# A change to a kernel

A Trainium2 kernel in raw Bass. Each change is traced through the code before it is run; then its result is given, and at the end why.

## The inputs

From the reference program:

~~~python
D_MODEL = 2048
BATCH = 1
SEQ = 256
DEPTH = 2
SB_HEADS = 8
SB_HEAD_DIM = 128
SB_WIDTH = SB_HEADS * SB_HEAD_DIM
GLA_HEADS = 4
GLA_KEY_DIM = 128
GLA_VAL_DIM = 256
GLA_KEY_WIDTH = GLA_HEADS * GLA_KEY_DIM
GLA_VAL_WIDTH = GLA_HEADS * GLA_VAL_DIM
GLA_GATE_RANK = 16
GLA_GATE_NORM = 16.0
GLA_CHUNK = 64
MLA_HEADS = 16
MLA_Q_RANK = 512
MLA_KV_RANK = 512
MLA_NOPE_DIM = 128
MLA_ROPE_DIM = 64
MLA_V_DIM = 128
MLA_WIDTH = MLA_HEADS * MLA_V_DIM
ROPE_THETA = 10000.0
Q_BLOCK = 128
NORM_EPS = 1e-6
EVEN_SIZES = (SB_WIDTH, SB_WIDTH, SB_WIDTH, SB_WIDTH,
              GLA_KEY_WIDTH, GLA_KEY_WIDTH, GLA_VAL_WIDTH, GLA_VAL_WIDTH, GLA_GATE_RANK)
EVEN_IN = sum(EVEN_SIZES)
EVEN_MIX = SB_WIDTH + GLA_VAL_WIDTH
ODD_SIZES = (MLA_Q_RANK, MLA_KV_RANK, MLA_ROPE_DIM, MLA_WIDTH)
ODD_IN = sum(ODD_SIZES)
N_EVEN = (DEPTH + 1) // 2
N_ODD = DEPTH // 2
kernel_name = 'hybrid_stickbreak_gla_mla_trunk'
_drawn_inputs = setup_inputs
def setup_inputs(seed: int = 0) -> dict:
    key = jax.random.key(seed)
    ks = jax.random.split(key, 20)
    f32 = jnp.float32
    def dense(k, shape, fan_in):
        return jax.random.normal(k, shape, f32) * (fan_in ** -0.5)
    def gain(k, shape):
        return 1.0 + 0.02 * jax.random.normal(k, shape, f32)
    x = jax.random.normal(ks[0], (BATCH, SEQ, D_MODEL), f32)
    offset = jax.random.randint(ks[1], (BATCH, 1), 0, 1024, dtype=jnp.int32)
    positions = jnp.arange(SEQ, dtype=jnp.int32)[None, :] + offset
    return {
        'x': x,
        'positions': positions,
        'ln_even': gain(ks[2], (N_EVEN, D_MODEL)),
        'w_in_even': dense(ks[3], (N_EVEN, D_MODEL, EVEN_IN), D_MODEL),
        'gla_alpha_up': dense(ks[4], (N_EVEN, GLA_GATE_RANK, GLA_KEY_WIDTH), GLA_GATE_RANK),
        'gla_alpha_bias': 0.1 * jax.random.normal(ks[5], (N_EVEN, GLA_KEY_WIDTH), f32),
        'gla_norm': gain(ks[6], (N_EVEN, GLA_VAL_DIM)),
        'w_out_even': dense(ks[7], (N_EVEN, EVEN_MIX, D_MODEL), EVEN_MIX),
        'ln_odd': gain(ks[8], (N_ODD, D_MODEL)),
        'w_in_odd': dense(ks[9], (N_ODD, D_MODEL, ODD_IN), D_MODEL),
        'q_norm': gain(ks[10], (N_ODD, MLA_Q_RANK)),
        'w_q_up': dense(ks[11], (N_ODD, MLA_Q_RANK, MLA_HEADS * (MLA_NOPE_DIM + MLA_ROPE_DIM)), MLA_Q_RANK),
        'kv_norm': gain(ks[12], (N_ODD, MLA_KV_RANK)),
        'w_kv_up': dense(ks[13], (N_ODD, MLA_KV_RANK, MLA_HEADS * (MLA_NOPE_DIM + MLA_V_DIM)), MLA_KV_RANK),
        'w_out_odd': dense(ks[14], (N_ODD, MLA_WIDTH, D_MODEL), MLA_WIDTH),
        'final_norm': gain(ks[15], (D_MODEL,)),
    }
def setup_inputs(seed=0):
    import zlib
    import numpy as np
    out = dict(_drawn_inputs(seed))
    spreads = {}
    factors = {'ln_even': 3.121,
     'gla_alpha_bias': 3.44,
     'gla_norm': 7.119,
     'ln_odd': 8.0,
     'q_norm': 8.0,
     'kv_norm': 8.0,
     'final_norm': 2.743}
    for name, (base, spread) in spreads.items():
        noise = np.random.default_rng([zlib.crc32(name.encode()), seed]).standard_normal(out[name].shape)
        drawn = base * np.exp(spread * noise) if base else spread * noise
        out[name] = jnp.asarray(drawn.astype(out[name].dtype))
    for name, factor in factors.items():
        out[name] = (out[name] * factor).astype(out[name].dtype)
    return out
~~~

## The kernel

This version passes the check below. Parts that the changes do not touch are left out, as marked.

~~~python
from contextlib import ExitStack
import numpy as np
import concourse.bass as bass
from concourse import mybir
from concourse.alu_op_type import AluOpType as ALU
ACT = mybir.ActivationFunctionType
F32 = mybir.dt.float32
F32R = mybir.dt.float32r
I32 = mybir.dt.int32
P = 128
D = 2048
T = 2
KT = D // P
# ... lines 14 to 21 left out
GR = 16
ROPE = 64
QH = DH + ROPE
LAT = 512
# ... lines 26 to 39 left out
O_KR, O_GATE = 2 * LAT, 2 * LAT + ROPE
B_GQK, B_SBQK, B_MIX, B_OUT0, B_LAT, B_GATE, B_MLA, B_OUT1 = 0, 2, 6, 14, 18, 20, 24, 28
C_GQK, C_SBQK, C_MIX, C_OUT0, C_LAT, C_GATE, C_MLA = 0, 2, 6, 14, 18, 20, 24
C_OUT1 = C_MLA + 2 * PAIRS
# ... lines 44 to 55 left out
def pieces_through(c, part="even"):
    if part == "up":
        return c * 2 + (NP * B_MLA - 2 * C_MLA + 2)
    b0 = {"even": B_GQK - C_GQK, "gate": B_GATE - C_GATE, "out": B_OUT1 - C_OUT1}[part]
    return c * NP + (NP * b0 + NP)
# ... lines 61 to 68 left out
def build(nc, x, positions, ln_even, w_in_even, gla_alpha_up, gla_alpha_bias, gla_norm, w_out_even,
# ... lines 70 to 76 left out
    with ExitStack() as ctx:
        def sb(name, shape, dt=F32):
            return ctx.enter_context(nc.sbuf_tensor(name, shape, dt))
        def sem(name):
            return ctx.enter_context(nc.semaphore(name))
        ps = ctx.enter_context(nc.psum_tensor("ps", [P, 8, CW], F32))
# ... lines 83 to 86 left out
        narrow_hi, narrow_lo = narrow[:, 0:KT * ROPE], narrow[:, KT * ROPE:]
        a_hi = sb("a_hi", [P, KT, T * P], F32R)
        a_lo = sb("a_lo", [P, KT, T * P], F32R)
        xs = sb("xs", [P, T, D])
        ys = sb("ys", [P, T, D])
        even = sb("even", [P, 10240])
        work = sb("work", [P, 2048 + 3584])
        qk_t = even[:, 0:4096].rearrange("p (h q) -> p h q", h=2 * SBH)
        gqk_t = even[:, 4096:6144].rearrange("p (e t n) -> p e t n", e=2, t=T)
        g_q, g_k = even[:, 4096:5120], even[:, 5120:6144]
        k_both = even[:, 9728:10240]
        vals = even[:, 6144:10240].rearrange("p (t n) -> p t n", t=T)
        kr_raw = even[:, 5120:6144]
        kr_two_parts = narrow[:, :].rearrange("p (k a n) -> p k a n", k=KT, a=2)
# ... lines 101 to 117 stand in the diff
        sq_junk = work[:, 4096:4608]
        ga_raw = work[:, 3072:3072 + KT * GR]
        ga_two_parts = narrow[:, 0:KT * 2 * GR].rearrange("p (k a n) -> p k a n", k=KT, a=2)
        ga_hi, ga_lo = ga_two_parts[:, :, 0, :], ga_two_parts[:, :, 1, :]
        g_b = work[:, 2048:3072]
        g_u = work[:, 3072:4096]
        att = work[:, 4096:5120]
        att_x = work[:, 5120:5632]
        g_bias = work[:, 4096:4608]
        alpha_raw = work[0:6 * GR, 4608:5120]
        alpha_parts = narrow[0:6 * GR, 1024:1536]
# ... lines 129 to 131 left out
        tri_r, one_r = narrow_hi[:, 768:896], narrow_hi[:, 896:1024]
        s_hi, s_lo = ([w[:, 0:512], w[:, 512:768]] for w in (narrow_hi, narrow_lo))
# ... lines 134 to 168 left out
        x_landed = [sem(f"x_landed{n}") for n in range(4 * T)]
        gains_landed, bias_landed, alpha_landed, gla_g_landed = (sem(n) for n in ("gains_landed", "bias_landed", "alpha_landed", "gla_g_landed"))
        first_gains_landed, zeros_ready = sem("first_gains_landed"), sem("zeros_ready")
        x_half_landed = [sem(f"x_half_landed{t}") for t in range(T)]
        half_landed, half_hi, half_lo, first_hi = sem("half_landed"), sem("half_hi"), sem("half_lo"), sem("first_hi")
        pos_landed, fin_landed = sem("pos_landed"), sem("fin_landed")
        raw_landed = [sem(f"raw_landed{s}") for s in range(RAW)]
        hi_ready, lo_ready, piece_used = sem("hi_ready"), sem("lo_ready"), sem("piece_used")
        evac_a, evac_d = sem("evac_a"), sem("evac_d")
        t_done, t_free_a, t_free_d = sem("t_done"), sem("t_free_a"), sem("t_free_d")
        consts, pool_seq = sem("consts"), sem("pool_seq")
        gain_done, gain_ready = sem("gain_done"), sem("gain_ready")
        sq_ready, ms_ready, rstd_ready = sem("sq_ready"), sem("ms_ready"), sem("rstd_ready")
        silu_ready = sem("silu_ready")
        res_added = sem("res_added")
        ga_landed, ga_ready, gat_done, gat_ready, u_done, u_ready = (sem(n) for n in ("ga_landed", "ga_ready", "gat_done", "gat_ready", "u_done", "u_ready"))
        alpha_hi_ready, alpha_ready = sem("alpha_hi_ready"), sem("alpha_ready")
        ua_ready, ue_ready, g_ready, b_done, b_ready = (sem(n) for n in ("ua_ready", "ue_ready", "g_ready", "b_done", "b_ready"))
        gd_ready, ge_ready, gq_ready, lev_done, lev_copied = (sem(n) for n in ("gd_ready", "ge_ready", "gq_ready", "lev_done", "lev_copied"))
        att_ready, go_done, gy_ready, gg_ready = (sem(n) for n in ("att_ready", "go_done", "gy_ready", "gg_ready"))
        k_turned, v_written, v_turned = sem("k_turned"), sem("v_written"), sem("v_turned")
        sk_ready, sz_done, sabs_ready, sexp_ready, slog_ready, ssp_ready, ssel_ready = (sem(n) for n in ("sk_ready", "sz_done", "sabs_ready", "sexp_ready", "slog_ready", "ssp_ready", "ssel_ready"))
        sarg_done, sw_ready, swm_ready, sy_done, sy_ready = (sem(n) for n in ("sarg_done", "sw_ready", "swm_ready", "sy_done", "sy_ready"))
        ones_ready, shi_ready, slo_ready = sem("ones_ready"), sem("shi_ready"), sem("slo_ready")
        ang_ready, trig_ready = sem("ang_ready"), sem("trig_ready")
# ... lines 194 to 199 stand in the diff
            sem(n) for n in ("sc_done", "sc_max", "nmx_ready", "p_ready", "rinv_ready", "my_done", "my_ready"))
        res_gained, fin_a, fin_d, out_written = (sem(n) for n in ("res_gained", "fin_a", "fin_d", "out_written"))
        HW = CW // 2
        TAIL = 3 * CW
        def tail_half(i):
            return slice(TAIL + HW * i, TAIL + HW * i + HW)
        def halves(v, L):
            w = v.rearrange("p (m a l) -> p m a l", a=2, l=L)
            return w[:, :, 0, :], w[:, :, 1, :]
        def query_raw(s):
            heads = raw[:, s, 0:PK * 2 * QH].rearrange("p (g n) -> p g n", n=QH)
# ... lines 211 to 217 left out
        def _(sp):
# ... lines 219 to 225 left out
            def x_quarter(s):
                cols = slice(CW * s, CW * s + CW)
# ... lines 228 to 248 left out
            sp.dma_start(g_bias, gla_alpha_bias.to_broadcast([P, GH * DH])).then_inc(bias_landed, 16)
            for r in range(6):
                sp.dma_start(alpha_raw[GR * r:GR * r + GR, :], gla_alpha_up[0]).then_inc(alpha_landed, 16)
            sp.dma_start(gla_g[:, :], gla_norm.to_broadcast([P, GV])).then_inc(gla_g_landed, 16)
# ... lines 253 to 278 left out
            sp.dma_start(fin_g, final_norm.rearrange("(a d) -> a d", a=1).to_broadcast([P, D])).then_inc(fin_landed, 16)
# ... lines 280 to 290 left out
        def _(pool):
# ... lines 292 to 348 left out
            for c in (C1, C2, C3):
                step(g.tensor_scalar(turn, red[:, :, :, :], c, None, ALU.mult))
                step(g.tensor_tensor(ang[:, :, :, :], ang[:, :, :, :], turn, ALU.subtract))
# ... lines 352 to 360 left out
            for lev in range(8):
                L = P >> lev
# ... lines 363 to 368 left out
                ref = b0[:, :, L - 1:L].to_broadcast([P, GH * T * P // (2 * L), L])
                g.tensor_tensor(e0, ref, b0, ALU.subtract).then_inc(gd_ready, 1)
# ... lines 371 to 375 left out
                else:
                    g.tensor_tensor(e1, b1, ref, ALU.subtract).then_inc(gd_ready, 1)
# ... lines 378 to 388 left out
            def two_heads(i, turned=False):
                for par in range(2):
                    g.tensor_copy(k_head[par], even[:, bass.ds(i * 512 + (2048 + 256 * par), 256)]).then_inc(sk_ready, 1)
# ... lines 392 to 409 left out
            for n in range(2):
                pool.wait_ge(silu_ready, 4 + n)
                pool.wait_ge(evac_a, C_MIX + 6 + 2 * n)
                for t in range(T):
                    v = ys[:, t, SBH * DH + CW * n:SBH * DH + CW * n + CW].rearrange("p (h e) -> p h e", h=2)
                    g.tensor_tensor(v, v, gla_g[:, :].unsqueeze(1).to_broadcast([P, 2, GV]), ALU.mult).then_inc(gg_ready, 1)
            inverse_root(16, 24, GV, 2 + 8)
            def add_residual(c0, n):
                pool.wait_ge(evac_a, c0 + n + 1)
# ... lines 419 to 424 left out
                step(g.tensor_tensor(ssum[:, dst:dst + 2], v[:, :, 0], v[:, :, 1], ALU.add))
            g.tensor_tensor(ident_two[:, :], ident[:, 0:ROPE], ident[:, ROPE:P], ALU.add).then_inc(consts, 1)
            pool.sem_inc(res_added, 2)
            for n in range(4):
                add_residual(C_OUT0, n)
            stream_sums(24, 2)
            inverse_root(2, 4, D, None)
            for t in range(T):
                g.tensor_copy(cos4[:, t, :, :], cos_[:, t, 0, :].unsqueeze(1).to_broadcast([P, 4, ROPE // 2]))
                g.tensor_copy(sin4[:, t, 0:2, :], sin_[:, t, 1, :].unsqueeze(1).to_broadcast([P, 2, ROPE // 2]))
                g.tensor_copy(sin4[:, t, 2:4, :], sin_[:, t, 0, :].unsqueeze(1).to_broadcast([P, 2, ROPE // 2])).then_inc(table_ready, 1)
# ... lines 436 to 442 stand in the diff
            g.tensor_tensor(m2[:, :, 0:h2], kr_tok[:, :, h2:], sin_[:, :, 0, :], ALU.mult)
            g.tensor_tensor(m2[:, :, h2:], kr_tok[:, :, 0:h2], sin_[:, :, 1, :], ALU.mult).then_inc(rope_seq, 1)
            pool.wait_ge(rope_seq, 1)
            for h in range(2):
                g.tensor_tensor(kr_two[:, :, :, h, :], m1.rearrange("p t (a c) -> p t a c", a=2), m2.rearrange("p t (a c) -> p t a c", a=2),
                                ALU.add).then_inc(kr_roped, 1)
            inverse_root(4, 8, LAT, 22)
            pool.wait_ge(rstd_ready, 4)
            for n in range(4):
                kind, t = divmod(n, T)
                part = lat[:, t, LAT * kind:LAT * kind + LAT]
                g.tensor_scalar(part, part, rstd[:, 4 + n:5 + n], None, ALU.mult).then_inc(lat_ready, 1)
            with pool.Fori(0, PAIRS) as p:
                pool.wait_ge(evac_d, p * 2 + (C_MLA + 1))
                g.tensor_tensor(q_rot, q_cos, q_sin, ALU.add).then_inc(rope_seq, 1)
# ... lines 458 to 473 left out
        def _(act):
            a = nc.scalar
            def high_part(ring, s, w):
                if w != PK * 2 * QH:
                    return a.activation(w_hi[:, ring, 0:w], raw[:, s, 0:w], ACT.Copy)
                nope, rope = query_raw(s)
                a.activation(query_nope(w_hi, ring), nope, ACT.Copy)
                a.activation(query_rope(w_hi, ring)[:, 0, :, :, :], rope[:, 0, :, :, :], ACT.Copy)
                return a.activation(query_rope(w_hi, ring)[:, 1, :, :, :], rope[:, 1, :, :, :], ACT.Copy)
            def piece(b, s, w=FULL):
                act.wait_ge(piece_used, b * NP + (s - RING + 1))
# ... lines 485 to 492 left out
            def evac(par, c, dst, scale=1.0, func=ACT.Copy, part="even"):
                act.wait_ge(piece_used, pieces_through(c, part))
                a.activation(dst, ps[:, 2 * par, :][:, 0:dst.shape[-1]], func, scale=scale).then_inc(evac_a, 1)
            def prep(us, gain=None):
                def step(s, banks=(0, 1)):
                    for bank in banks:
                        act.wait_ge(t_done, 2 * us[s] + bank + 1)
                        k = 4 * s + 2 * bank
                        if gain is None:
                            ins = a.activation(a_hi[:, k:k + 2, :], ps[:, 4 + bank, :].rearrange("p (k n) -> p k n", k=2), ACT.Copy)
                        else:
                            for kk in range(2):
                                ins = a.activation(a_hi[:, k + kk, :], ps[:, 4 + bank, 256 * kk:256 * kk + 256], ACT.Copy,
# ... lines 506 to 514 left out
            for half in range(2):
                for t in range(T):
                    cols = slice(HW * half, HW * half + HW)
# ... lines 518 to 521 left out
            a.activation(w_hi[:, 0, 0:CW], raw[:, 0, 0:CW], ACT.Copy).then_inc(half_hi, 1)
            act.wait_ge(gain_ready, 1)
            act.wait_ge(t_done, 1)
            for kk in range(2):
                a.activation(a_hi[:, kk, :], ps[:, 4, 256 * kk:256 * kk + 256], ACT.Copy,
                             scale=gain_t[:, kk:kk + 1]).then_inc(t_free_a if kk else first_hi, 1)
            act.wait_ge(raw_landed[0], 16)
            a.activation(w_hi[:, 0, CW:], raw[:, 0, CW:], ACT.Copy).then_inc(hi_ready, 1)
            x_prep(0, (1,))
            for s in range(1, RING):
# ... lines 532 to 534 left out
                a.activation(w_hi[:, s, :], raw[:, s, :], ACT.Copy).then_inc(hi_ready, 1)
            def gates_split():
                act.wait_ge(ga_landed, 16)
                a.activation(ga_hi, ga_raw.rearrange("p (k n) -> p k n", k=KT), ACT.Copy).then_inc(ga_ready, 1)
# ... lines 539 to 542 left out
            def heads_out(c):
# ... lines 544 to 546 left out
                a.activation(dst, ps[:, 4, :].rearrange("p (h q) -> p h q", h=2), ACT.Copy, scale=scale).then_inc(t_free_a, 1)
# ... lines 548 to 552 left out
            def alpha_high():
                act.wait_ge(alpha_landed, 16 * 6)
                a.activation(alpha_parts, alpha_raw, ACT.Copy).then_inc(alpha_hi_ready, 1)
# ... lines 556 to 560 left out
            for c in range(C_MIX):
# ... lines 562 to 570 left out
                evac(par, c, stg[par][:, 0, :], r0)
# ... lines 572 to 578 left out
            def two_heads(i, between=None, turned=False):
                ahead(i * 2 + B_MIX, between=between)
                evac(0, i * 2 + C_MIX, vals[:, 0, bass.ds(i * CW, CW)], r0)
                a.preload_act_table_set("natural_log_exp_and_others")
                if turned:
                    act.wait_ge(evac_d, i * 2 + (C_MIX + 1))
# ... lines 585 to 594 left out
                for par in range(2):
                    act.wait_ge(ssel_ready, i * 2 + (par + 1))
                    a.activation(s_hi[par], sp_[par], ACT.Copy).then_inc(shi_ready, 1)
# ... lines 598 to 603 left out
                evac(1, i * 2 + (C_MIX + 1), ys[:, 0, bass.ds(i * CW, CW)], r0, ACT.Silu)
                act.wait_ge(evac_d, i * 2 + (C_MIX + 2))
# ... lines 606 to 609 left out
            a.activation(tri_r, neg_tri[:, :], ACT.Copy).then_inc(ones_ready, 1)
            a.activation(one_r, neg_one[:, :], ACT.Copy).then_inc(ones_ready, 1)
# ... lines 612 to 621 left out
            def outputs(b, c, added, plans, part="even", end=False):
                for n, plan in enumerate(plans):
# ... lines 624 to 628 left out
                    evac(n % 2, c + n, stg[n % 2][:, 0, :], part=part)
            def stream_squares(n, c, added, a0):
                def fn():
                    act.wait_ge(res_added, n + 3 + added)
                    act.wait_ge(evac_d, c + n + 1)
# ... lines 634 to 647 left out
            evac(0, C_LAT, lat[:, 0, 0:CW], r1)
            def kr_weights():
                act.wait_ge(kr_landed, 16)
                a.activation(kr_hi, kr_raw.rearrange("p (k n) -> p k n", k=KT), ACT.Copy).then_inc(krw_ready, 1)
            ahead(B_LAT + 1, between={4: [kr_weights]})
            evac(1, C_LAT + 1, lat[:, 0, CW:2 * CW], r1)
            def latent_squares():
                act.wait_ge(evac_a, C_GATE)
                act.wait_ge(evac_d, C_GATE)
                for n in range(4):
                    kind, t = divmod(n, T)
                    squares(lat[:, t, CW * kind:CW * kind + CW], ssum[:, 4 + n:5 + n], sq_junk)
            def kr_taken():
                act.wait_ge(kr_done, 1)
# ... lines 662 to 673 stand in the diff
                ahead(B_GATE + n, following=UP if n == 3 else FULL, between=between)
                cols = slice(CW * n, CW * n + CW)
                evac(n % 2, C_GATE + n, ys[:, 0, cols], r1, ACT.Silu, part="gate")
                act.wait_ge(evac_d, C_GATE + n + 1)
                a.activation(ys[:, 1, cols], ys[:, 1, cols], ACT.Silu).then_inc(silu_ready, 1)
            act.wait_ge(rstd_ready, 4)
            z_prep = prep(STEPS_Z)
            def softmax(p):
                act.wait_ge(nmx_ready, p + 1)
                for t in (1, 0):
                    for h in range(2):
                        cols = (slice(0, P), slice(P, 384))[t]
# ... lines 686 to 688 left out
            def weights_out(p):
                act.wait_ge(t_done, 2 * U_LAST + 1 if p is None else p * 2 + (2 * (U_MLA - 1) + 1))
                a.activation(p_t[:, 0, :], ps[:, 4, 0:384], ACT.Copy).then_inc(t_free_a, 1)
            def turn_of(i, par, first=False, last=False):
                p = i * 2 + par
                nxt = (FULL,) * 4 if last else UP
                def up_piece(k):
                    act.wait_ge(piece_used, p * 4 + (NP * B_MLA + 4 + k - (RING - 1)))
                    s = 4 * (1 - par) + k
                    act.wait_ge(raw_landed[s], i * 16 + (16 * (B_MLA + 1) + (16 if par else 0)))
                    high_part(k, s, nxt[k]).then_inc(hi_ready, 1)
# ... lines 700 to 709 stand in the diff
                if not first:
                    weights_out(p)
                up_piece(3)
            turn_of(0, 0, first=True)
            turn_of(0, 1)
            with act.Fori(1, PAIRS // 2 - 1) as i:
                turn_of(i, 0)
                turn_of(i, 1)
            turn_of(PAIRS // 2 - 1, 0)
            turn_of(PAIRS // 2 - 1, 1, last=True)
            z_prep(0)
            softmax(PAIRS - 1)
            outputs(B_OUT1, C_OUT1, 4, (
# ... lines 723 to 725 left out
                {3: [stream_squares(2, C_OUT1, 4, 32)]}), part="out", end=True)
            for t in range(T):
# ... lines 728 to 732 left out
                for n, part in enumerate((xs[:, t, 2 * CW:3 * CW], xs[:, t, CW + HW:2 * CW])):
                    a.activation(part, part, ACT.Copy, scale=rstd[:, 8 + t:9 + t]).then_inc(fin_a, 1)
                    act.wait_ge(fin_a, 2 * t + n + 1)
                    act.dma_start(out_d[t][:, 2 * CW:3 * CW] if n == 0 else out_d[t][:, CW + HW:2 * CW], part).then_inc(out_written, 16)
        @block.vector
        def _(dve):
            v = nc.vector
            def low_part(ring, s, w):
                if w != PK * 2 * QH:
                    return v.tensor_tensor(w_lo[:, ring, 0:w], raw[:, s, 0:w], w_hi[:, ring, 0:w].bitcast(F32), ALU.subtract)
                nope, rope = query_raw(s)
                v.tensor_tensor(query_nope(w_lo, ring), nope, query_nope(w_hi, ring).bitcast(F32), ALU.subtract)
                for kk in range(PK):
                    ins = v.tensor_tensor(query_rope(w_lo, ring)[:, kk, :, :, :], rope[:, kk, :, :, :],
                                          query_rope(w_hi, ring)[:, kk, :, :, :].bitcast(F32), ALU.subtract)
# ... lines 748 to 757 left out
            def evac(par, c, dst, scale, part="even"):
                dve.wait_ge(piece_used, pieces_through(c, part))
                v.tensor_scalar(dst, ps[:, 2 * par + 1, :][:, 0:dst.shape[-1]], scale, None, ALU.mult).then_inc(evac_d, 1)
            def prep(us, gain=None):
                def step(s, banks=(0, 1)):
                    for bank in banks:
                        k = 4 * s + 2 * bank
                        dve.wait_ge(t_free_a, freed(us[s]) + bank + 1)
                        if gain is None:
                            ins = v.tensor_tensor(a_lo[:, k:k + 2, :], ps[:, 4 + bank, :].rearrange("p (k n) -> p k n", k=2),
                                                  a_hi[:, k:k + 2, :].bitcast(F32), ALU.subtract)
                        else:
                            for kk in range(2):
                                ins = v.scalar_tensor_tensor(
                                    out=a_lo[:, k + kk, :], in0=ps[:, 4 + bank, 256 * kk:256 * kk + 256],
                                    scalar=gain_t[:, gain + k + kk:gain + k + kk + 1],
                                    in1=a_hi[:, k + kk, :].bitcast(F32), op0=ALU.mult, op1=ALU.subtract)
# ... lines 775 to 781 left out
            v.tensor_tensor(w_lo[:, 0, 0:CW], raw[:, 0, 0:CW], w_hi[:, 0, 0:CW].bitcast(F32), ALU.subtract).then_inc(half_lo, 1)
# ... lines 783 to 785 left out
            v.tensor_tensor(w_lo[:, 0, CW:], raw[:, 0, CW:], w_hi[:, 0, CW:].bitcast(F32), ALU.subtract).then_inc(lo_ready, 1)
# ... lines 787 to 791 left out
            def gates_split():
# ... lines 793 to 795 left out
                v.tensor_tensor(ga_lo, ga_raw.rearrange("p (k n) -> p k n", k=KT), ga_hi.bitcast(F32), ALU.subtract).then_inc(ga_ready, 1)
            r0, r1 = rstd[:, 0:1], rstd[:, 1:2]
            def decayed(lev):
                L = P >> lev
# ... lines 800 to 815 left out
            def copied(lev):
# ... lines 817 to 821 left out
                L = P >> lev
                dve.wait_ge(consts, 9)
                dve.wait_ge(lev_done, levels_done(lev + 1))
                for t in range(T):
                    dve.wait_ge(lev_copied, levels_copied(lev) + t)
                    v.copy_predicated(att[:, 512 * t:512 * t + 512].rearrange("p (h b a l) -> p h b a l", h=GH, a=2, l=L)[:, :, :, 1, :],
                                      masks[:, lev - 1, t, :].bitcast(I32).rearrange("p (b l) -> p b l", l=L).unsqueeze(1).to_broadcast([P, GH, P // (2 * L), L]),
# ... lines 829 to 834 left out
            def alpha_low():
                rows = slice(4 * GR, 6 * GR)
                dve.wait_ge(alpha_hi_ready, 1)
                v.tensor_tensor(alpha_parts[rows, :], alpha_raw[rows, :], alpha_parts[rows, :].bitcast(F32), ALU.subtract).then_inc(alpha_ready, 1)
            def gates_taken():
# ... lines 840 to 844 left out
                v.tensor_tensor(ga_parts[2 * GR:4 * GR, :], down, ga_parts[0:2 * GR, :].bitcast(F32), ALU.subtract).then_inc(gat_ready, 1)
# ... lines 846 to 853 left out
            def log_gates():
                dve.wait_ge(ue_ready, 2)
                v.scalar_tensor_tensor(out=g_u, in0=g_u, scalar=0.0, in1=g_e2, op0=ALU.min, op1=ALU.subtract).then_inc(g_ready, 1)
# ... lines 857 to 860 left out
            for c in range(C_MIX):
# ... lines 862 to 870 left out
                evac(par, c, stg[par][:, 1, :], r1)
# ... lines 872 to 877 left out
            def two_heads(i, between=None):
                ahead(i * 2 + B_MIX, between=between)
                evac(0, i * 2 + C_MIX, vals[:, 1, bass.ds(i * CW, CW)], r1)
# ... lines 881 to 888 left out
                def keys_rest():
                    for par in range(2):
                        dve.wait_ge(shi_ready, i * 2 + (par + 1))
                        v.tensor_tensor(s_lo[par], sp_[par], s_hi[par].bitcast(F32), ALU.subtract).then_inc(slo_ready, 1)
                ahead(i * 2 + (B_MIX + 1), between={2: [keys_rest]})
                evac(1, i * 2 + (C_MIX + 1), ys[:, 1, bass.ds(i * CW, CW)], r1)
                dve.wait_ge(silu_ready, 2)
                dve.wait_ge(evac_a, C_MIX + 2)
                dve.wait_ge(silu_ready, i + 1)
                dve.wait_ge(evac_a, i * 2 + C_MIX)
# ... lines 899 to 914 left out
            def outputs(b, c, plans, part="even", end=False):
                for n, plan in enumerate(plans):
# ... lines 917 to 920 left out
                    dve.wait_ge(piece_used, pieces_through(c + n, part))
                    dst = xs[:, 1, CW * n:CW * n + CW]
                    v.tensor_tensor(dst, dst, ps[:, 2 * (n % 2) + 1, :], ALU.add).then_inc(evac_d, 1)
# ... lines 924 to 931 left out
            evac(0, C_LAT, lat[:, 1, 0:CW], r1)
            def kr_weights():
                dve.wait_ge(krw_ready, 1)
                v.tensor_tensor(kr_lo, kr_raw.rearrange("p (k n) -> p k n", k=KT), kr_hi.bitcast(F32), ALU.subtract).then_inc(krw_ready, 1)
            ahead(B_LAT + 1, between={5: [kr_weights]})
            evac(1, C_LAT + 1, lat[:, 1, CW:2 * CW], r1)
            def kr_scaled():
                dve.wait_ge(kr_back, 1)
                for t in range(T):
                    v.tensor_scalar(kr_tok[:, t, :], ps[:, 7, 256 + ROPE * t:256 + ROPE * t + ROPE], rstd[:, 2 + t:3 + t],
                                    None, ALU.mult).then_inc(kr_evac, 1)
# ... lines 943 to 950 stand in the diff
                ahead(B_GATE + n, following=UP if n == 3 else FULL, between=between)
                evac(n % 2, C_GATE + n, ys[:, 1, CW * n:CW * n + CW], r1, part="gate")
            dve.wait_ge(rstd_ready, 4)
            def weighted(i, par):
                dve.wait_ge(my_done, i * 4 + (2 * par + 2))
                for h in range(2):
                    for t in range(T):
                        y = ys[:, t, bass.ds(i * (4 * DH) + (2 * par + h) * DH, DH)]
                        v.scalar_tensor_tensor(out=y, in0=ps[:, 3, (2 * h + t) * DH:(2 * h + t + 1) * DH],
                                               scalar=rinv[:, 2 * h + t:2 * h + t + 1], in1=y,
                                               op0=ALU.mult, op1=ALU.mult).then_inc(my_ready, 1)
# ... lines 962 to 969 left out
            def masked(p):
                for t in (1, 0):
                    dve.wait_ge(sc_done, p * 2 + (2 - t))
                    v.memset(idle[:, t:t + 1], 0.0)
                    for h in range(2):
                        cols = (slice(0, P), slice(P, 384))[t]
# ... lines 976 to 978 left out
                dve.wait_ge(sc_max, p * 4 + 4)
                v.tensor_scalar(nmx[:, :], mx[:, :], -MLA_SCALE, None, ALU.mult).then_inc(nmx_ready, 1)
            def turn_of(i, par, before=None, older=None, last=False):
                p = i * 2 + par
                nxt = (FULL,) * 4 if last else UP
                def up_piece(k):
                    dve.wait_ge(hi_ready, p * 4 + (NP * B_MLA + 5 + k))
                    low_part(k, 4 * (1 - par) + k, nxt[k]).then_inc(lo_ready, 1)
                if before is not None:
                    masked(p - 1)
                if older is not None:
# ... lines 990 to 1004 stand in the diff
                up_piece(3)
            dve.wait_ge(consts, 11)
            dve.wait_ge(table_out, 2)
            turn_of(0, 0)
            turn_of(0, 1, before=(0, 0))
            with dve.Fori(1, PAIRS // 2 - 1) as i:
                turn_of(i, 0, before=(i - 1, 1), older=(i - 1, 0))
                turn_of(i, 1, before=(i, 0), older=(i - 1, 1))
            i = PAIRS // 2 - 1
            turn_of(i, 0, before=(i - 1, 1), older=(i - 1, 0))
            turn_of(i, 1, before=(i, 0), older=(i - 1, 1), last=True)
# ... lines 1016 to 1022 left out
            outputs(B_OUT1, C_OUT1, (
                {1: [lambda: z_prep(1)], 2: [lambda: weights_out(PAIRS, last=True)], 3: [lambda: z_prep(2)], 4: [last_weighted], 5: [lambda: z_prep(3)]},
                {}, {}, {}), part="out", end=True)
# ... lines 1026 to 1052 left out
        def _(pe):
            m = nc.tensor
            def project(n0, c, par, wait=True, tiles=NP, k0=0, s0=0, n=CW, before=None, close=True, opened=False):
                if wait:
                    pe.wait_ge(evac_a, c - 1)
                    pe.wait_ge(evac_d, c - 1)
                for j in range(tiles):
# ... lines 1060 to 1063 left out
                    for kk in range(PK):
# ... lines 1065 to 1067 left out
                        for t in range(T):
                            acc = ps[:, 2 * par + t, 0:n]
                            tok = slice(t * P, t * P + P)
                            m.matmul(acc, a_hi[:, k, tok], hi, start=first, stop=False)
                            m.matmul(acc, a_hi[:, k, tok], lo, start=False, stop=False)
                            ins = m.matmul(acc, a_lo[:, k, tok], hi, start=False, stop=last)
                    ins.then_inc(piece_used, 1)
# ... lines 1075 to 1103 left out
            def both_parts(out_, n, ks):
                for k in ks:
                    w = narrow[:, 2 * n * k:2 * n * k + 2 * n]
                    m.matmul(out_, w, a_hi[:, k, :], start=k == 0, stop=False)
                    ins = m.matmul(out_, w, a_lo[:, k, :], start=False, stop=k == KT - 1)
# ... lines 1109 to 1136 left out
            def opening_first():
                def products(a, w, kk):
                    for t in range(T):
                        ins = m.matmul(ps[:, t, :], a[:, kk, t * P:t * P + P], w[:, 0, kk * CW:kk * CW + CW],
                                       start=kk == 0 and a is a_hi and w is w_hi, stop=False)
# ... lines 1142 to 1144 left out
                products(a_hi, w_hi, 0)
                pe.wait_ge(half_lo, 1)
                products(a_hi, w_lo, 0)
# ... lines 1148 to 1150 left out
                products(a_hi, w_hi, 1)
                pe.wait_ge(t_free_d, 1)
                for kk in range(PK):
                    products(a_lo, w_hi, kk)
                pe.wait_ge(lo_ready, 1)
                products(a_hi, w_lo, 1).then_inc(piece_used, 1)
            def opening_piece(j):
                products = [(PK * j + kk, slice(kk * CW, kk * CW + CW), t) for kk in range(PK) for t in range(T)]
                accs = [ps[:, t, :] for t in range(T)]
                toks = [slice(t * P, t * P + P) for t in range(T)]
                pe.wait_ge(hi_ready, j + 1)
                pe.wait_ge(t_free_a, j + 1)
                for k, w, t in products:
                    m.matmul(accs[t], a_hi[:, k, toks[t]], w_hi[:, j, w], start=False, stop=False)
                pe.wait_ge(lo_ready, j + 1)
                for k, w, t in products:
                    m.matmul(accs[t], a_hi[:, k, toks[t]], w_lo[:, j, w], start=False, stop=False)
                pe.wait_ge(t_free_d, j + 1)
                for k, w, t in products:
                    ins = m.matmul(accs[t], a_lo[:, k, toks[t]], w_hi[:, j, w], start=False, stop=False)
                ins.then_inc(piece_used, 1)
            def heads_transposed(c, par, u):
                pe.wait_ge(evac_a, c + 1)
                pe.wait_ge(evac_d, c + 1)
# ... lines 1175 to 1196 left out
            def level(lev):
# ... lines 1198 to 1213 left out
                L = P >> lev
                pe.wait_ge(gq_ready, 3 * lev + 2)
                pe.wait_ge(lev_copied, levels_copied(lev))
                for h in range(GH):
                    apart = 512 + P * (GH - 1 - 2 * h)
                    o = 3072 + P * h
                    queries = work[:, o:o + 2 * apart].rearrange("p (t n) -> p t n", t=T)[:, :, 0:P].rearrange("p t (b a l) -> p t b a l", a=2, l=L)
                    ins = m.matmul(ps[:, 6 + lev % 2, :].rearrange("p (t h n) -> p t h n", t=T, h=GH)[:, :, h, :],
                                   k_both[:, P * h:P * h + P], queries[:, :, :, 1, :], start=True, stop=True)
# ... lines 1223 to 1250 left out
            def two_heads(i, before=None):
                project(i * (2 * NP) + NP * B_MIX, i * 2 + C_MIX, 0, before=before)
                pe.wait_ge(lev_copied, levels_copied(8))
                for h in range(2):
                    pe.wait_ge(sk_ready, i * 2 + (h + 1))
                    ins = m.matmul(ps[:, 6, 256 * h:256 * h + 256], k_head[h][:, 0:P], even[:, bass.ds(i * 512 + 256 * h, 256)],
                                   start=h == 0, stop=True, skip_group_check=True)
                ins.then_inc(sz_done, 1)
                for h in range(2):
                    ins = m.matmul(ps[:, 7, P * h:P * h + P], k_head[h][:, P:2 * P], even[:, bass.ds(i * 512 + (256 * h + P), P)],
                                   start=h == 0, stop=True, skip_group_check=True)
                ins.then_inc(sz_done, 1)
                def later_keys():
# ... lines 1264 to 1266 left out
                    for s in (s_hi, s_lo):
                        m.matmul(first_block_later, one_r, s[1], start=False, stop=False, skip_group_check=True)
                        for par in range(2):
                            ins = m.matmul(ps[:, 6 + par, 0:512 - 256 * par], tri_r, s[par], start=False, stop=s is s_lo, skip_group_check=True)
# ... lines 1271 to 1274 left out
                for par in range(2):
                    pe.wait_ge(sy_ready, i * 2 + (par + 1))
                    pe.wait_ge(evac_d, i * 2 + (C_MIX + 1))
# ... lines 1278 to 1285 left out
            def heads_out(t):
                for h in range(GH):
                    o = ps[:, 2 + 4 * t + h // 2, GV * (h % 2):GV * (h % 2) + GV]
                    vc = slice(SBH * DH + GV * h, SBH * DH + GV * h + GV)
# ... lines 1290 to 1301 left out
            pe.wait_ge(evac_a, C_MIX + 7)
            pe.wait_ge(evac_d, C_MIX + 7)
            heads_out(1)
            pe.wait_ge(evac_a, C_MIX + 8)
            pe.wait_ge(evac_d, C_MIX + 8)
# ... lines 1307 to 1317 left out
            def last_chunk(n0, c):
                project(n0, c, 1, tiles=NP // 2, close=False)
                for t in range(T):
                    acc = ps[:, 2 + t, :]
                    tok = slice(t * P, t * P + P)
                    for j in range(NP // 2, NP):
                        s = j % RING
                        pe.wait_ge(lo_ready, n0 + (j + 1))
                        for kk in range(PK):
                            k = PK * j + kk
                            hi, lo = w_hi[:, s, kk * CW:kk * CW + CW], w_lo[:, s, kk * CW:kk * CW + CW]
                            m.matmul(acc, a_hi[:, k, tok], hi, start=False, stop=False)
                            m.matmul(acc, a_hi[:, k, tok], lo, start=False, stop=False)
                            ins = m.matmul(acc, a_lo[:, k, tok], hi, start=False, stop=k == KT - 1)
                    ins.then_inc(tail_done, 1)
            x1_steps = steps_from(U_PREP1)
            def x1_early(j):
                if j in (2, 4, 6):
                    n = j // 2 - 1
                    pe.wait_ge(res_added, n + 3)
                    pe.wait_ge(evac_d, C_OUT0 + n + 1)
                    transpose_step(x1_steps[n], n, xs)
            out_projection(B_OUT0, C_OUT0, (prepared(steps_from(U_PREPY), ys, y_ready, first=False), None, None, x1_early))
            def x1_last(j):
                if j == 2:
                    pe.wait_ge(res_added, 6)
                    pe.wait_ge(evac_d, C_OUT0 + 4)
# ... lines 1345 to 1377 left out
            def exact(out_, hi, lo, k, first, last, skip=False):
                m.matmul(out_, hi, a_hi[:, k, :], start=first, stop=False, skip_group_check=skip)
                m.matmul(out_, lo, a_hi[:, k, :], start=False, stop=False, skip_group_check=skip)
                return m.matmul(out_, hi, a_lo[:, k, :], start=False, stop=last, skip_group_check=skip)
            def projections(i, par, outputs_before=True):
                p = i * 2 + par
                pe.wait_ge(evac_a, p * 2 + (C_MLA - 1))
                pe.wait_ge(evac_d, p * 2 + (C_MLA - 1))
                for j in range(2):
# ... lines 1387 to 1393 left out
                    ins.then_inc(piece_used, 1)
                pe.wait_ge(evac_a, p * 2 + C_MLA)
                pe.wait_ge(evac_d, p * 2 + C_MLA)
# ... lines 1397 to 1405 left out
                ins.then_inc(kt_done, 1)
                if outputs_before:
                    pe.wait_ge(my_ready, p * 4 - 4)
                for j in (2, 3):
                    for k, hi, lo in kv_piece(j):
                        for t in range(T):
                            o, tok = ps[:, 3, 256 * t:256 * t + 256], slice(P * t, P * t + P)
                            m.matmul(o, a_hi[:, k, tok], hi[:, :, DH:], start=k == 4 and t == 0, stop=False, skip_group_check=True)
                            m.matmul(o, a_hi[:, k, tok], lo[:, :, DH:], start=False, stop=False, skip_group_check=True)
                            ins = m.matmul(o, a_lo[:, k, tok], hi[:, :, DH:], start=False, stop=k == 7, skip_group_check=True)
                    ins.then_inc(piece_used, 1)
# ... lines 1417 to 1425 left out
            def values_mixed(i, par, before=freed(U_MLA)):
                p = i * 2 + par
                for h in range(2):
                    if h == 0:
                        pe.wait_ge(t_free_a, p + (before + 1))
                    else:
                        pe.wait_ge(t_free_d, p + (before + 1))
                    o = ps[:, 3, 2 * DH * h:2 * DH * h + 2 * DH]
                    vh = slice(DH * h, DH * h + DH)
                    m.matmul(o[:, 0:DH], p_t[:, h, 0:P], v_tok[par][:, 0, vh], start=True, stop=True)
                    m.matmul(o[:, DH:2 * DH], p_t[:, h, P:2 * P], v_tok[par][:, 0, vh], start=True, stop=False)
                    m.matmul(o[:, DH:2 * DH], p_t[:, h, 2 * P:3 * P], v_tok[par][:, 1, vh], start=False, stop=True).then_inc(my_done, 1)
            def scores(i, par):
                p = i * 2 + par
                pe.wait_ge(evac_a, p * 2 + (C_MLA + 1))
                pe.wait_ge(evac_d, p * 2 + (C_MLA + 2))
# ... lines 1442 to 1454 stand in the diff
                transpose_step(STEPS_Z[s], s, ys)
            def turn_of(i, par, j, first=False, last=False):
                projections(i, par, outputs_before=not first)
                weights_transposed(j, 1 - par)
                scores(i, par)
                if last:
                    z_step(0)
                pe.wait_ge(evac_a, (i * 2 + par) * 2 + (C_MLA + 2))
                values_mixed(j, 1 - par)
            projections(0, 0, outputs_before=False)
            pe.wait_ge(krl_ready, 4)
# ... lines 1466 to 1502 left out
~~~

## The check

Each version is built for the chip and then run in the instruction-level simulator with its race detector on. The run must end, and the outputs must be finite and agree with the reference within bounds. A version can fail by a data race, a semaphore race, a deadlock, NaN or inf, wrong values, a read of memory that it has not written, or a refusal by the build. The simulator fills memory that was never written with NaN and refuses most reads of bytes that still belong to an earlier tile.

## Change 1, to the kernel above

~~~diff
--- before.py
+++ after.py
@@ -101,17 +101,18 @@
         kr_hi, kr_lo = kr_two_parts[:, :, 0, :], kr_two_parts[:, :, 1, :]
         lat = even[:, 0:2048].rearrange("p (t n) -> p t n", t=T)
         fin_g = even[:, 0:2048]
-        qn_t = even[:, 5888:6400]
-        kn_t = even[:, 6400:6912]
+        qn_first, kn_first = (even[:, o:o + 256].rearrange("p (h n) -> p h n", h=2) for o in (5888, 6144))
+        qn_hi, qn_lo = (w[:, 9, :].rearrange("p (h n) -> p h n", h=2) for w in (a_hi, a_lo))
+        kn_hi, kn_lo = (w[:, 10:12, :].rearrange("p h n -> p (h n)") for w in (a_hi, a_lo))
+        qr_parts = a_hi[:, 12:14, :]
         q_cos, q_sin, q_rot = even[:, 5120:5376], even[:, 5376:5632], even[:, 6912:7168]
         rows_c, rows_s = even[:, 2304:2560], even[:, 2560:2816]
         kr_two = even[:, 2816:3072].rearrange("p (t a h n) -> p t a h n", t=T, a=2, h=2)
         v_tok = [even[:, 7424 + 512 * i:7936 + 512 * i].rearrange("p (t n) -> p t n", t=T) for i in range(2)]
         cos4 = even[:, 8448:8704].rearrange("p (t b n) -> p t b n", t=T, b=4)
         sin4 = even[:, 8704:8960].rearrange("p (t b n) -> p t b n", t=T, b=4)
-        kz_hi = narrow_hi[:, 0:2 * T * P].rearrange("p (h q) -> p h q", h=2)
+        kr_both = narrow_hi[:, 0:T * P]
         kz_lo = narrow_lo[:, 0:2 * T * P].rearrange("p (h q) -> p h q", h=2)
-        qr_hi, qr_lo = a_hi[:, 2 * LAT // P, :], a_lo[:, 2 * LAT // P, :]
         p_t = even[:, 9472:10240].rearrange("p (h q) -> p h q", h=2)
         stg = [work[:, 1024 * i:1024 * i + 1024].rearrange("p (t n) -> p t n", t=T) for i in range(2)]
         junk = work[:, 0:2048]
@@ -194,6 +195,7 @@
         kr_landed, krw_ready, kr_done, kr_out, kr_back, kr_evac, kr_roped, krt_done, krt_ready, krz_clear = (
             sem(n) for n in ("kr_landed", "krw_ready", "kr_done", "kr_out", "kr_back", "kr_evac", "kr_roped", "krt_done", "krt_ready", "krz_clear"))
         rope_seq, qr_taken, qr_ready, kt_done = (sem(n) for n in ("rope_seq", "qr_taken", "qr_ready", "kt_done"))
+        kn_hi_ready = sem("kn_hi_ready")
         lat_ready, table_ready, table_out, krl_ready = (sem(n) for n in ("lat_ready", "table_ready", "table_out", "krl_ready"))
         tail_done, tail_added, pre_ready, stat_seq, stat_ready = (sem(n) for n in ("tail_done", "tail_added", "pre_ready", "stat_seq", "stat_ready"))
         sc_done, sc_max, nmx_ready, p_ready, rinv_ready, my_done, my_ready = (
@@ -436,7 +438,6 @@
             m1, m2 = (m.rearrange("p (t n) -> p t n", t=T) for m in (rope_m1[:, 0:T * ROPE], rope_m2[:, 0:T * ROPE]))
             h2 = ROPE // 2
             pool.wait_ge(kr_done, 1)
-            g.memset(kz_hi.bitcast(F32), 0.0).then_inc(krz_clear, 1)
             g.memset(kz_lo.bitcast(F32), 0.0).then_inc(krz_clear, 1)
             pool.wait_ge(kr_evac, 2)
             g.tensor_tensor(m1, kr_tok, cos_[:, :, :, :].rearrange("p t a c -> p t (a c)"), ALU.mult)
@@ -662,12 +663,9 @@
                 a.activation(kr_t, ps[:, 7, 0:T * P], ACT.Copy).then_inc(kr_out, 1)
             def kr_turned():
                 act.wait_ge(krt_done, 1)
-                act.wait_ge(krz_clear, 2)
                 a.activation(rows_c, ps[:, 6, T * P:2 * T * P], ACT.Copy).then_inc(table_out, 1)
                 a.activation(rows_s, ps[:, 7, 0:T * P], ACT.Copy).then_inc(table_out, 1)
-                for q in range(4):
-                    rows = slice(32 * q, 32 * q + 32)
-                    a.activation(kz_hi[rows, q % 2, :], ps[rows, 6, 0:T * P], ACT.Copy).then_inc(krt_ready, 1)
+                a.activation(kr_both, ps[:, 6, 0:T * P], ACT.Copy).then_inc(krt_ready, 1)
             lat_prep = prep((U_LAT, U_LAT + 1), 32)
             plans = ({1: [latent_squares], 4: [kr_taken]}, {}, {2: [kr_turned]}, {2: [lambda: lat_prep(0)], 4: [lambda: lat_prep(1)]})
             for n, between in enumerate(plans):
@@ -700,10 +698,15 @@
                 if not first:
                     softmax(p - 1)
                 up_piece(0)
-                evac(0, p * 2 + C_MLA, qn_t, part="up")
+                act.wait_ge(piece_used, pieces_through(p * 2 + C_MLA, "up"))
+                queries = ps[:, 0, :].rearrange("p (h t n) -> p h t n", h=2, t=T)
+                a.activation(qn_hi, queries[:, :, 1, :], ACT.Copy)
+                a.activation(qn_first, queries[:, :, 0, :], ACT.Copy).then_inc(evac_a, 1)
                 up_piece(1)
                 act.wait_ge(rope_seq, p + 2)
-                a.activation(qr_hi, q_rot, ACT.Copy).then_inc(qr_taken, 1)
+                a.activation(qr_parts, q_rot.unsqueeze(1).to_broadcast([P, 2, T * P]), ACT.Copy).then_inc(qr_taken, 1)
+                act.wait_ge(kt_done, p + 1)
+                a.activation(kn_hi, ps[:, 2, :], ACT.Copy).then_inc(kn_hi_ready, 1)
                 up_piece(2)
                 act.wait_ge(piece_used, pieces_through(p * 2 + (C_MLA + 1), "up"))
                 a.activation(v_tok[par].rearrange("p t n -> p (t n)"), ps[:, 3, :], ACT.Copy).then_inc(evac_a, 1)
@@ -943,8 +946,9 @@
             def kr_rest():
                 for q in range(4):
                     rows = slice(32 * q, 32 * q + 32)
-                    dve.wait_ge(krt_ready, 4)
-                    v.tensor_tensor(kz_lo[rows, q % 2, :], ps[rows, 6, 0:T * P], kz_hi[rows, q % 2, :].bitcast(F32), ALU.subtract).then_inc(krl_ready, 1)
+                    dve.wait_ge(krt_ready, 1)
+                    dve.wait_ge(krz_clear, 1)
+                    v.tensor_tensor(kz_lo[rows, q % 2, :], ps[rows, 6, 0:T * P], kr_both[rows, :].bitcast(F32), ALU.subtract).then_inc(krl_ready, 1)
             lat_prep = prep((U_LAT, U_LAT + 1), 32)
             plans = ({}, {1: [kr_scaled]}, {4: [kr_rest]}, {2: [lambda: lat_prep(0)], 4: [lambda: lat_prep(1)]})
             for n, between in enumerate(plans):
@@ -990,15 +994,21 @@
                     dve.wait_ge(rinv_ready, p - 1)
                     weighted(*older)
                 up_piece(0)
+                dve.wait_ge(evac_a, p * 2 + (C_MLA + 1))
+                v.tensor_tensor(qn_lo, ps[:, 0, :].rearrange("p (h t n) -> p h t n", h=2, t=T)[:, :, 1, :], qn_hi.bitcast(F32), ALU.subtract)
                 dve.wait_ge(piece_used, pieces_through(p * 2 + C_MLA, "up"))
                 v.tensor_tensor(q_cos, ps[:, 1, 0:T * P], rows_c, ALU.mult)
                 v.tensor_tensor(q_sin[0:ROPE, :], ps[ROPE:P, 1, 0:T * P], rows_s[ROPE:P, :], ALU.mult)
                 v.tensor_tensor(q_sin[ROPE:P, :], ps[0:ROPE, 1, 0:T * P], rows_s[0:ROPE, :], ALU.mult).then_inc(evac_d, 1)
                 up_piece(1)
                 dve.wait_ge(qr_taken, p + 1)
-                v.tensor_tensor(qr_lo, q_rot, qr_hi.bitcast(F32), ALU.subtract).then_inc(qr_ready, 1)
-                dve.wait_ge(kt_done, p + 1)
-                v.tensor_copy(kn_t, ps[:, 2, :]).then_inc(evac_d, 1)
+                for q in range(4):
+                    own, other = slice(32 * q, 32 * q + 32), slice(32 * (q ^ 1), 32 * (q ^ 1) + 32)
+                    ins = v.tensor_tensor(qr_parts[other, q % 2, :], q_rot[own, :], qr_parts[own, q % 2, :].bitcast(F32), ALU.subtract)
+                ins.then_inc(qr_ready, 1)
+                dve.wait_ge(kn_hi_ready, p + 1)
+                v.tensor_copy(kn_first, ps[:, 2, :].rearrange("p (h t n) -> p h t n", h=2, t=T)[:, :, 0, :])
+                v.tensor_tensor(kn_lo, ps[:, 2, :], kn_hi.bitcast(F32), ALU.subtract).then_inc(evac_d, 1)
                 up_piece(2)
                 if before is not None:
                     weights_out(p)
@@ -1442,13 +1452,17 @@
                 pe.wait_ge(qr_ready, p + 1)
                 for t in (1, 0):
                     n, tok = P * (t + 1), slice(P * t, P * t + P)
-                    o = ps[:, 7 - t, 0:2 * n]
-                    m.matmul(o, qr_hi[:, tok], kz_hi[:, :, 0:n], start=True, stop=False, skip_group_check=True)
-                    m.matmul(o, qr_hi[:, tok], kz_lo[:, :, 0:n], start=False, stop=False, skip_group_check=True)
-                    m.matmul(o, qr_lo[:, tok], kz_hi[:, :, 0:n], start=False, stop=False, skip_group_check=True)
                     for h in range(2):
-                        ins = m.matmul(o[:, n * h:n * h + n], qn_t[:, 256 * h + P * t:256 * h + P * t + P], kn_t[:, 256 * h:256 * h + n],
-                                       start=False, stop=True, skip_group_check=True)
+                        o = ps[:, 7 - t, n * h:n * h + n]
+                        m.matmul(o, qr_parts[:, h, tok], kr_both[:, 0:n], start=h == 0, stop=False, skip_group_check=True)
+                        m.matmul(o, qr_parts[:, h, tok], kz_lo[:, h, 0:n], start=False, stop=False, skip_group_check=True)
+                        if t:
+                            keys_hi, keys_lo = kn_hi[:, 256 * h:256 * h + n], kn_lo[:, 256 * h:256 * h + n]
+                            m.matmul(o, qn_hi[:, h, :], keys_hi, start=False, stop=False, skip_group_check=True)
+                            m.matmul(o, qn_hi[:, h, :], keys_lo, start=False, stop=False, skip_group_check=True)
+                            ins = m.matmul(o, qn_lo[:, h, :], keys_hi, start=False, stop=True, skip_group_check=True)
+                        else:
+                            ins = m.matmul(o, qn_first[:, h, :], kn_first[:, h, :], start=False, stop=True, skip_group_check=True)
                     ins.then_inc(sc_done, 1)
             def z_step(s):
                 pe.wait_ge(my_ready, PAIRS * (s + 1))
~~~

### Trace

1. Hunks in order.
- Aliases: `qn_t`/`kn_t` are replaced by `qn_first` (even 5888:6144), `kn_first` (6144:6400), `qn_hi/lo` (row 9 of `a_hi`/`a_lo`) and `kn_hi/lo` (rows 10:12), and `qr_hi`/`qr_lo` by `qr_parts` (`a_hi` rows 12:14). `kz_hi` is replaced by `kr_both` (narrow_hi 0:256).
- New semaphore `kn_hi_ready`.
- Pool: one memset and one `krz_clear` increment go.
- Act `kr_turned`: the `krz_clear` wait goes, and one copy increments `krt_ready` once.
- Act turn: bank 0 is split into `qn_hi` and `qn_first`; `q_rot` is broadcast into `qr_parts`; `kn_hi` comes from bank 2.
- Vector `kr_rest`: waits become `krt_ready` 1 and `krz_clear` 1.
- Vector turn: `qn_lo`, four quadrant subtractions, `kn_first`, `kn_lo`.
- PE `scores`: per-head products into banks 6 and 7.

2. Setup semaphores. Pool now gives `krz_clear` 1 and Vector waits for 1. Act gives `krt_ready` 1 and Vector waits for 1. PE waits `krl_ready` 4, and the loop over q still gives 4. The removed Act wait ordered its writes after Pool's memset of `kz_hi`. That memset is gone, and the remaining one covers narrow_lo only. Does the `kr_both` write overtake PE's reads of the kr weights in `narrow`? `kr_taken` waits `kr_done` 1 on Act earlier, so it does not. Vector writes `kz_lo` after the `krz_clear` wait. These counts agree.

3. Key contents. `kr_two` has partition blocks (a, h), both h filled with the same key by the `for h in range(2)` loop on Pool. Blocks q and q^1 therefore hold equal keys. `kr_both` takes all 128 rows of bank 6, columns 0:256. `kz_lo[rows, q % 2]` gets the low part and the other head's rows stay zero.

4. `qr_parts` by hand. After the Act broadcast, both slices hold the high part.
- q=0 writes rows 32:64 of slice 0 from rows 0:32 of slice 0.
- q=1 writes rows 0:32 of slice 1 from rows 32:64 of slice 1.
- q=2 writes 96:128 of slice 0, from 64:96.
- q=3 writes 64:96 of slice 1, from 96:128.

Does a later read meet an earlier write? Reads are (block 0, slice 0), (1,1), (2,0), (3,1); writes are (1,0), (0,1), (3,0), (2,1). The sets are disjoint. Head h against `kr_both` gives own rows hi·hi plus other rows lo·hi with the same key, and `kz_lo[:, h]` adds hi·lo. This is the old three-term sum.

5. Legality of those subtractions. Both SBUF inputs start in the same quadrant (`own`), so the Vector hang condition in the Trainium skill, two SBUF inputs starting in different quadrants, is not met. The output starts in another quadrant; the existing `q_sin` lines also shift partitions between input and output. The `.bitcast(F32)` input and F32R output have the form of the old `qr_lo` line.

6. Rows 9 to 13 of `a_hi`/`a_lo`: does anyone else own them? `lat_prep` steps 0 and 1 write k = 4*s+2*bank, rows 0 to 7. The kv products end at `k == 7`. The gate projection reads all 16 rows, but Act's first `qn_hi` write waits `piece_used` at NP*B_MLA+2, past every gate piece; matmuls complete in order. At the far end, `z_prep(2)` and `z_prep(3)` rewrite rows 8 to 15 after `t_done` for their z steps, which PE issues after the last `scores`. Further aliases at lines 129 to 168 are not shown.

7. Bank 0, turn p. Act waits `pieces_through(2p+C_MLA, "up")` = NP*B_MLA+4p+2, copies `qn_hi`, then `qn_first` with `evac_a` reaching 2p+C_MLA+1. Act is strict FIFO, so the increment covers both. Vector waits exactly `p * 2 + (C_MLA + 1)` before `qn_lo`: p=0 gives C_MLA+1, p=1 gives C_MLA+3. Act and Vector reads of bank 0 are thus ordered. PE refills bank 0 in turn p+1 after both counts reach 2p+C_MLA+1; Vector's is on the last `q_sin`, behind `qn_lo`. No bank collision follows.

8. Bank 2. Act waits `kt_done` p+1, copies `kn_hi`, increments `kn_hi_ready`; Vector waits p+1, then reads bank 2 twice, and `evac_d` goes to 2p+C_MLA+2. PE waits `evac_d` p*2+C_MLA before the next keys, which is the previous turn's second increment. Act's read is covered through Vector's wait.

9. Is there a cycle? Vector now waits on Act's first evacuation. Act before it needs `softmax(p-1)`, fed by `masked(p-1)`, which Vector runs at its turn's start, and `up_piece(0)`, which needs PE only. Act's wait on `rope_seq` p+2 needs Pool, which needs Vector's first `evac_d`, already released by Act. Act's `kt_done` wait sits before `up_piece(2)`: PE needs pieces 0 to 3 of turn p, all prepared in turn p-1 (or before turn 0), and the prior turn's evacuations. The `my_ready` wait comes after `kt_done`. For the last turn only the piece widths differ. No cycle appears; the middle of PE's key code is left out.

10. Overwrites against `scores(p)`. PE runs `projections(p+1)` after `scores(p)`. `qn_hi` and `qn_first` wait on its pieces, `kn_hi` on its `kt_done`, `qr_parts` on `rope_seq`, behind Vector's `evac_d` of turn p+1. Vector's low parts follow those. Pool rewriting `q_rot` waits `evac_d` 2(p+1)+C_MLA+1, after Vector's reads of turn p. All are held.

11. Availability for PE: `evac_a` +1 covers `qn_hi`/`qn_first`, `evac_d` +2 covers `qn_lo`, `kn_hi` (through the chain), `kn_lo`, `kn_first`, and `qr_ready` covers `qr_parts`. The high half of `qr_parts` is by Act before `qr_taken`. Nothing is read unwritten.

12. PSUM flags. t=1: bank 6, heads at 0:256 and 256:512; t=0: bank 7, 0:128 and 128:256. `start=h == 0` clears the bank's bits once; head 1's first product finds clear bits on its disjoint columns and overwrites. Had head 1 used start, it would only clear a finished group anyway. `sc_done` increments once per t, as `masked` expects (+1 for t=1, +2 for t=0).

13. Indices. Old query slice 256h+128t equals (h t n); `[:, :, 1, :]` is t=1 and serves t=1 only, `[:, :, 0, :]` serves t=0. Keys for t=1 are all 256 of head h, row 10+h of `a_hi`; for t=0 the first 128. The three-term split has the precision the projections rely on. Each matmul pairs F32R with F32R or F32 with F32. One extra semaphore and no new SBUF are used.

14. Weighing. No count, region or flag fails. The riskiest access is `kn_hi` in rows 10:12, read by Vector and PE and rewritten each turn; `act.wait_ge(kt_done, p + 1)` with PE's `evac_d` wait closes it. What remains is an unseen alias of the upper rows. The forecast is a pass.

Verdict before the run: it passes the check (chance of passing: 87 in 100).

### Result

The version passed the check.

## Why change 1 passed

A near version failed with a data race:

~~~text
PsumBankConflict: PSUM bank conflict (core 0): DVE READ(ps) and the earlier Activation READ(ps) both use PSUM bank 0, partitions 0-31, and nothing orders them: the earlier instruction is Activation instruction #373 and engine DVE is only synchronized with Activation instructions through #372.
Prior Instruction I-2142 : ACT Activation out=[dt.float32@even_set+5888:[[10240, 128], [1, 256]]] in=[dt.float32@ps_set:[[4096, 128], [256, 2], [1, 128]], 0, 1, 0] func=ActivationFunctionType.Copy  update:S[evac_a]++1
[cut]
~~~

From that version to this one:

~~~diff
--- before.py
+++ after.py
@@ -196,5 +196,5 @@
             sem(n) for n in ("kr_landed", "krw_ready", "kr_done", "kr_out", "kr_back", "kr_evac", "kr_roped", "krt_done", "krt_ready", "krz_clear"))
         rope_seq, qr_taken, qr_ready, kt_done = (sem(n) for n in ("rope_seq", "qr_taken", "qr_ready", "kt_done"))
-        qn_hi_ready, kn_hi_ready = sem("qn_hi_ready"), sem("kn_hi_ready")
+        kn_hi_ready = sem("kn_hi_ready")
         lat_ready, table_ready, table_out, krl_ready = (sem(n) for n in ("lat_ready", "table_ready", "table_out", "krl_ready"))
         tail_done, tail_added, pre_ready, stat_seq, stat_ready = (sem(n) for n in ("tail_done", "tail_added", "pre_ready", "stat_seq", "stat_ready"))
@@ -701,5 +701,5 @@
                 act.wait_ge(piece_used, pieces_through(p * 2 + C_MLA, "up"))
                 queries = ps[:, 0, :].rearrange("p (h t n) -> p h t n", h=2, t=T)
-                a.activation(qn_hi, queries[:, :, 1, :], ACT.Copy).then_inc(qn_hi_ready, 1)
+                a.activation(qn_hi, queries[:, :, 1, :], ACT.Copy)
                 a.activation(qn_first, queries[:, :, 0, :], ACT.Copy).then_inc(evac_a, 1)
                 up_piece(1)
@@ -995,5 +995,5 @@
                     weighted(*older)
                 up_piece(0)
-                dve.wait_ge(qn_hi_ready, p + 1)
+                dve.wait_ge(evac_a, p * 2 + (C_MLA + 1))
                 v.tensor_tensor(qn_lo, ps[:, 0, :].rearrange("p (h t n) -> p h t n", h=2, t=T)[:, :, 1, :], qn_hi.bitcast(F32), ALU.subtract)
                 dve.wait_ge(piece_used, pieces_through(p * 2 + C_MLA, "up"))
@@ -1007,7 +1007,6 @@
                     ins = v.tensor_tensor(qr_parts[other, q % 2, :], q_rot[own, :], qr_parts[own, q % 2, :].bitcast(F32), ALU.subtract)
                 ins.then_inc(qr_ready, 1)
-                dve.wait_ge(kt_done, p + 1)
+                dve.wait_ge(kn_hi_ready, p + 1)
                 v.tensor_copy(kn_first, ps[:, 2, :].rearrange("p (h t n) -> p h t n", h=2, t=T)[:, :, 0, :])
-                dve.wait_ge(kn_hi_ready, p + 1)
                 v.tensor_tensor(kn_lo, ps[:, 2, :], kn_hi.bitcast(F32), ALU.subtract).then_inc(evac_d, 1)
                 up_piece(2)
~~~

The risky spot is bank 0. ScalarE now reads it twice, into `qn_hi` and then `qn_first`, and VectorE reads it for `qn_lo`. The deciding rule is on the skill's PSUM page: two engines reading one bank and quadrant at once is a collision, reads against reads included. The message enforces the same rule.

In the near version VectorE waited on `qn_hi_ready`, attached to the first copy. The message says VectorE was synchronized through #372, while #373, output `even_set+5888` (`qn_first`), was still unordered. The message names the ScalarE read. The VectorE read is likely `qn_lo`, the first after that wait.

Now `dve.wait_ge(evac_a, p * 2 + (C_MLA + 1))` waits for the increment on the `qn_first` copy: C_MLA+1 at p=0, C_MLA+3 at p=1. Both ScalarE reads precede any VectorE read of bank 0.

Bank 2 had the same shape. The near version copied `kn_first` after `kt_done` alone, beside ScalarE's `kn_hi` copy. The wait on `kn_hi_ready` now stands before both VectorE reads. The near run stopped at bank 0, so the bank 2 conflict alone was not run.

For the next overwrite, PE waits `evac_a` and `evac_d` at 2p+C_MLA+1 for bank 0, and `evac_d` at 2p+C_MLA+2 for bank 2.

On a chip. No chip run of this version is shown, and a pass in the simulator leaves that open.

The trace in hindsight. The forecast was right. Step 7 decided it: it tied VectorE's wait to the increment on the second bank 0 copy and recounted the values. Step 8 did the same for bank 2.
Step 9 is false where it says "For the last turn only the piece widths differ": PE's last turn also runs `z_step(0)` between `scores` and `values_mixed`. It is false too where it says that `up_piece(0)` "needs PE only": on Act that piece also waits on `raw_landed[s]`, the landing of a DMA, and the code that issues it is left out.
Step 9's count of pieces needed before `kt_done` and step 6's order of the later z steps rested on left-out lines. The pass settles the alias doubt left in step 14 for the simulator only.

To carry over. When one evacuation of a PSUM bank and quadrant is split into several reads by two engines, check that what the second engine waits on covers the first engine's last read of that bank, not only the one that produced its operand.
